# Layer-boundary scheduling of the weight-split look-ahead on the Scalar and Vector queues, and a finer input wait for the dense FFN's first tile

A Trainium2 kernel in raw Bass, reviewed for correctness before it was run.

## The reference

~~~python
import jax, jax.numpy as jnp
from jax import lax
import numpy as np
D_MODEL = 1024
BATCH = 1
SEQ = 256
DEPTH = 2
CHUNK = 64
N_HEADS = 16
N_KV_HEADS = 4
HEAD_DIM = 64
WINDOW = 128
WINDOW_CHUNKS = WINDOW // CHUNK
BAND = WINDOW_CHUNKS * CHUNK
CONV_DIM = 512
CONV_WIDTH = 31
D_FF = 2816
N_EXPERTS = 8
TOP_K = 2
D_FF_EXPERT = 3584
ALPHA = (2.0 * DEPTH) ** 0.25
BETA = (8.0 * DEPTH) ** -0.25
LN_EPS = 1e-5
Q_DIM = N_HEADS * HEAD_DIM
KV_DIM = N_KV_HEADS * HEAD_DIM
IN_DIM = Q_DIM + 2 * KV_DIM + 2 * CONV_DIM + 2 * D_MODEL
N_DENSE = (DEPTH + 1) // 2
N_MOE = DEPTH // 2
MASK_VALUE = -1e30
kernel_name = "hybrid_conformer_swa_sink_moe_trunk"
def layer_norm(x, g, b):
    xf = x.astype(jnp.float32)
    mu = jnp.mean(xf, axis=-1, keepdims=True)
    var = jnp.mean(jnp.square(xf - mu), axis=-1, keepdims=True)
    y = (xf - mu) * lax.rsqrt(var + LN_EPS)
    return (y * g.astype(jnp.float32) + b.astype(jnp.float32)).astype(x.dtype)
def conformer_conv(u, dw_w, dw_b, ln_g, ln_b, w_out):
    a, g = jnp.split(u, 2, axis=-1)
    z = a * jax.nn.sigmoid(g)
    z = lax.conv_general_dilated(
        z, dw_w[:, None, :].astype(z.dtype), window_strides=(1,),
        padding=[(CONV_WIDTH - 1, 0)],
        dimension_numbers=('NWC', 'WIO', 'NWC'),
        feature_group_count=CONV_DIM) + dw_b
    z = jax.nn.silu(layer_norm(z, ln_g, ln_b))
    return z @ w_out
def band_chunks(t, nc):
    b = t.shape[0]
    tc = t.reshape(b, nc, CHUNK, N_KV_HEADS, HEAD_DIM)
    parts = [jnp.pad(tc, ((0, 0), (w, 0), (0, 0), (0, 0), (0, 0)))[:, :nc]
             for w in range(WINDOW_CHUNKS - 1, 0, -1)] + [tc]
    return jnp.concatenate(parts, axis=2)
def window_sink_attention(q, k, v, sinks):
    b, s, _ = q.shape
    nc = s // CHUNK
    grp = N_HEADS // N_KV_HEADS
    qc = q.reshape(b, nc, CHUNK, N_KV_HEADS, grp, HEAD_DIM)
    kb = band_chunks(k.reshape(b, s, N_KV_HEADS, HEAD_DIM), nc)
    vb = band_chunks(v.reshape(b, s, N_KV_HEADS, HEAD_DIM), nc)
    scores = jnp.einsum('bnqhgd,bnkhd->bnhgqk', qc, kb).astype(jnp.float32) * (HEAD_DIM ** -0.5)
    chunk_idx = jnp.arange(nc, dtype=jnp.int32)[:, None]
    q_pos = chunk_idx * CHUNK + jnp.arange(CHUNK, dtype=jnp.int32)[None, :]
    k_pos = chunk_idx * CHUNK + jnp.arange(BAND, dtype=jnp.int32)[None, :] - (WINDOW_CHUNKS - 1) * CHUNK
    dist = jnp.abs(q_pos[:, :, None] - k_pos[:, None, :]).astype(jnp.float32)
    slopes = 2.0 ** (-8.0 * jnp.arange(1, N_HEADS + 1, dtype=jnp.float32) / N_HEADS)
    slopes = slopes.reshape(N_KV_HEADS, grp)
    scores = scores - slopes[None, None, :, :, None, None] * dist[None, :, None, None, :, :]
    valid = (k_pos >= 0)[None, :, None, None, None, :]
    scores = jnp.where(valid, scores, MASK_VALUE)
    sink = sinks.astype(jnp.float32).reshape(N_KV_HEADS, grp)[None, None, :, :, None]
    m = jnp.maximum(jnp.max(scores, axis=-1), sink)
    p = jnp.exp(scores - m[..., None])
    denom = jnp.sum(p, axis=-1) + jnp.exp(sink - m)
    probs = (p / denom[..., None]).astype(vb.dtype)
    out = jnp.einsum('bnhgqk,bnkhd->bnqhgd', probs, vb)
    return out.reshape(b, s, Q_DIM)
def swiglu(h, w1, w3, w2):
    return (jax.nn.silu(h @ w1) * (h @ w3)) @ w2
def moe_swiglu(h, w_router, w1, w3, w2):
    b, s, d = h.shape
    t = h.reshape(b * s, d)
    logits = (t @ w_router).astype(jnp.float32)
    top_v, top_i = lax.top_k(logits, TOP_K)
    top_w = jax.nn.softmax(top_v, axis=-1)
    gates = jnp.sum(jax.nn.one_hot(top_i, N_EXPERTS, dtype=jnp.float32) * top_w[..., None], axis=1)
    out = jnp.zeros_like(t)
    for e in range(N_EXPERTS):
        out = out + gates[:, e:e + 1].astype(t.dtype) * swiglu(t, w1[e], w3[e], w2[e])
    return out.reshape(b, s, d)
def setup_inputs(seed: int = 0) -> dict:
    key = jax.random.key(seed)
    ks = jax.random.split(key, 24)
    f32 = jnp.float32
    D = D_MODEL
    def nrm(k, shape, std):
        return jax.random.normal(k, shape, f32) * std
    x = nrm(ks[0], (BATCH, SEQ, D), 1.0)
    c = nrm(ks[1], (BATCH, D), 1.0)
    w_ada = nrm(ks[2], (DEPTH, D, 6 * D), 0.5 * D ** -0.5)
    gate_offset = jnp.tile(jnp.concatenate([jnp.zeros((2 * D,), f32), jnp.ones((D,), f32)]), 2)
    b_ada = nrm(ks[3], (DEPTH, 6 * D), 0.02) + gate_offset
    col_scale = jnp.concatenate([jnp.ones((Q_DIM + KV_DIM,), f32), jnp.full((KV_DIM,), BETA, f32),
                                 jnp.ones((2 * CONV_DIM + 2 * D,), f32)])
    w_in = nrm(ks[4], (DEPTH, D, IN_DIM), D ** -0.5) * col_scale
    conv_dw_w = nrm(ks[5], (DEPTH, CONV_WIDTH, CONV_DIM), CONV_WIDTH ** -0.5)
    conv_dw_b = nrm(ks[6], (DEPTH, CONV_DIM), 0.02)
    conv_ln_g = 1.0 + nrm(ks[7], (DEPTH, CONV_DIM), 0.02)
    conv_ln_b = nrm(ks[8], (DEPTH, CONV_DIM), 0.02)
    w_conv_out = nrm(ks[9], (DEPTH, CONV_DIM, D), CONV_DIM ** -0.5)
    w_attn_out = nrm(ks[10], (DEPTH, Q_DIM, D), Q_DIM ** -0.5)
    attn_sinks = nrm(ks[11], (DEPTH, N_HEADS), 0.5)
    w_o = nrm(ks[12], (DEPTH, D, D), BETA * D ** -0.5)
    post_ln_g = 1.0 + nrm(ks[13], (DEPTH, 2, D), 0.02)
    post_ln_b = nrm(ks[14], (DEPTH, 2, D), 0.02)
    ffn_w1 = nrm(ks[15], (N_DENSE, D, D_FF), D ** -0.5)
    ffn_w3 = nrm(ks[16], (N_DENSE, D, D_FF), D ** -0.5)
    ffn_w2 = nrm(ks[17], (N_DENSE, D_FF, D), BETA * D_FF ** -0.5)
    moe_router = nrm(ks[18], (N_MOE, D, N_EXPERTS), D ** -0.5)
    moe_w1 = nrm(ks[19], (N_MOE, N_EXPERTS, D, D_FF_EXPERT), D ** -0.5)
    moe_w3 = nrm(ks[20], (N_MOE, N_EXPERTS, D, D_FF_EXPERT), D ** -0.5)
    moe_w2 = nrm(ks[21], (N_MOE, N_EXPERTS, D_FF_EXPERT, D), BETA * D_FF_EXPERT ** -0.5)
    return {"x": x, "c": c, "w_ada": w_ada, "b_ada": b_ada, "w_in": w_in,
            "conv_dw_w": conv_dw_w, "conv_dw_b": conv_dw_b, "conv_ln_g": conv_ln_g, "conv_ln_b": conv_ln_b,
            "w_conv_out": w_conv_out, "w_attn_out": w_attn_out, "attn_sinks": attn_sinks, "w_o": w_o,
            "post_ln_g": post_ln_g, "post_ln_b": post_ln_b,
            "ffn_w1": ffn_w1, "ffn_w3": ffn_w3, "ffn_w2": ffn_w2,
            "moe_router": moe_router, "moe_w1": moe_w1, "moe_w3": moe_w3, "moe_w2": moe_w2}
def reference(x, c, w_ada, b_ada, w_in, conv_dw_w, conv_dw_b, conv_ln_g, conv_ln_b,
              w_conv_out, w_attn_out, attn_sinks, w_o, post_ln_g, post_ln_b,
              ffn_w1, ffn_w3, ffn_w2, moe_router, moe_w1, moe_w3, moe_w2):
    splits = [Q_DIM, Q_DIM + KV_DIM, Q_DIM + 2 * KV_DIM, Q_DIM + 2 * KV_DIM + 2 * CONV_DIM,
              Q_DIM + 2 * KV_DIM + 2 * CONV_DIM + D_MODEL]
    c_act = jax.nn.silu(c)
    for l in range(DEPTH):
        mod = (c_act @ w_ada[l] + b_ada[l])[:, None, :]
        sh1, sc1, g1, sh2, sc2, g2 = jnp.split(mod, 6, axis=-1)
        h = x * (1.0 + sc1) + sh1
        proj = h @ w_in[l]
        q, k, v, u, gate_a, gate_b = jnp.split(proj, splits, axis=-1)
        y_conv = conformer_conv(u, conv_dw_w[l], conv_dw_b[l], conv_ln_g[l], conv_ln_b[l], w_conv_out[l])
        y_attn = window_sink_attention(q, k, v, attn_sinks[l]) @ w_attn_out[l]
        merged = jax.nn.sigmoid(gate_a) * y_conv + jax.nn.sigmoid(gate_b) * y_attn
        y = merged @ w_o[l]
        x = layer_norm(ALPHA * x + g1 * y, post_ln_g[l, 0], post_ln_b[l, 0])
        h = x * (1.0 + sc2) + sh2
        if l % 2 == 0:
            i = l // 2
            y = swiglu(h, ffn_w1[i], ffn_w3[i], ffn_w2[i])
        else:
            i = l // 2
            y = moe_swiglu(h, moe_router[i], moe_w1[i], moe_w3[i], moe_w2[i])
        x = layer_norm(ALPHA * x + g2 * y, post_ln_g[l, 1], post_ln_b[l, 1])
    return x
_drawn_inputs = setup_inputs
def setup_inputs(seed=0):
    import zlib
    import numpy as np
    out = dict(_drawn_inputs(seed))
    spreads = {}
    factors = {'conv_dw_b': 4.455, 'conv_ln_g': 8.0, 'conv_ln_b': 5.363, 'attn_sinks': 8.0}
    for name, (base, spread) in spreads.items():
        noise = np.random.default_rng([zlib.crc32(name.encode()), seed]).standard_normal(out[name].shape)
        drawn = base * np.exp(spread * noise) if base else spread * noise
        out[name] = __import__('jax').numpy.asarray(drawn.astype(out[name].dtype))
    for name, factor in factors.items():
        out[name] = (out[name] * factor).astype(out[name].dtype)
    return out
~~~

## The kernel before

This version passed the check below.

Parts that the change does not touch are left out, as marked.

~~~python
from contextlib import ExitStack
import concourse.bass as bass
from concourse import mybir
F32 = mybir.dt.float32
F32R = mybir.dt.float32r
I32 = mybir.dt.int32
ALU = mybir.AluOpType
ACT = mybir.ActivationFunctionType
AX = mybir.AxisListType
P = 128
D = 1024
KB = D // P
S = 256
TB = S // P
DEPTH = 2
HEADS, KV_HEADS, HD = 16, 4, 64
GRP = HEADS // KV_HEADS
CHUNK = 64
CONV = 512
CB = CONV // P
TAPS = 31
PAD = TAPS - 1
DFF = 2816
FT = 256
NFT = DFF // FT
E = 8
DFFE = 3584
ET = 512
NET = DFFE // ET
ALPHA = (2.0 * DEPTH) ** 0.25
EPS = 1e-5
FAR = -1e38
SLOTS = 7
GRAIN = 2048
AHEAD = 3
ITEM_GRAINS = 6 * NET
TAPS_STEP = 9
MAX_ITEMS = E + 3
C_BADA, C_LNG, C_LNB, C_C, C_CG, C_CB, C_DWB, C_DW = 0, 96, 128, 160, 168, 176, 184, 256
def mixing_steps(l):
    ada = [(0, i) for i in range(4, 10)] if l == 0 else [(1, 6), (1, 7)]
    main = [("u", l, 0), ("u", l, 1), ("kv", l, 0), ("q", l, 0), ("scores", l, 0), ("q", l, 1),
            ("scores", l, 1), ("probsT", l, 0), ("gate", l, 0), ("pv", l, 0),
            ("scores", l, 2), ("probsT", l, 1), ("gate", l, 1), ("pv", l, 1),
            ("scores", l, 3), ("probsT", l, 2), ("gate", l, 2), ("pv", l, 2),
            ("probsT", l, 3), ("gate", l, 3), ("pv", l, 3), ("convT", l, 0), ("attn_out", l, 0),
            ("normT", l, 0), ("attn_out", l, 1), ("gains", 2 * l, 0), ("conv_out", l, 0),
            ("w_o", l, 0), ("w_o", l, 1)]
    out = []
    for n, step in enumerate(main):
        fill = ada and step[0] in ("u", "kv", "q", "gate") and n >= 2
        if fill:
            al, ai = ada.pop(0)
            out += [("ada", al, ai), step, ("ada_cols", al, ai)]
        else:
            out.append(step)
    assert not ada
    return out
def all_steps():
    steps = []
    for i in range(4):
        steps += [("ada", 0, i), ("ada_cols", 0, i)]
    steps += [("turn", 0, 0)] + mixing_steps(0)
    steps += [("ada", 0, 10), ("ada", 0, 11), ("ada_cols", 0, 10), ("turn", 1, 0), ("ada_cols", 0, 11)]
    steps += [("ffn_up", 0, 0), ("ffn_up", 0, 1), ("ffn_down", 0, 0)]
    for f in range(2, NFT):
        if f < 6:
            steps += [("ada", 1, f - 2), ("ffn_up", 0, f), ("ada_cols", 1, f - 2), ("ffn_down", 0, f - 1)]
        else:
            steps += [("ffn_up", 0, f), ("ffn_down", 0, f - 1)]
    steps += [("gains", 1, 0), ("ffn_down", 0, NFT - 1)]
    steps += [("ada", 1, 4), ("ada", 1, 5), ("ada_cols", 1, 4), ("turn", 2, 0), ("ada_cols", 1, 5)]
    steps += mixing_steps(1)
    steps += [("ada", 1, 8), ("ada", 1, 9), ("ada_cols", 1, 8), ("ada_cols", 1, 9), ("turn", 3, 0),
              ("router", 1, 0), ("ada", 1, 10), ("ranks", 1, 0), ("ada", 1, 11), ("ada_cols", 1, 10),
              ("ada_cols", 1, 11)]
    return steps
NORMALISE_IN = {("q", 1): 0, ("gate", 0): 1, ("gate", 1): 2, ("gate", 2): 3}
SPLIT_STEPS = ("u", "q", "kv", "gate", "conv_out", "attn_out", "w_o", "ffn_up", "ffn_down")
def granules(steps):
    load = []
    for kind, l, i in steps:
        if kind == "ada" or kind in SPLIT_STEPS:
            load += [(kind, l, i, g) for g in range(1 if kind == "ffn_down" else 2)]
    return load
def up_at(f):
    return 0 if f == 0 else 6 * f - 2
def down_at(f):
    return 6 * f + 8 if f < NET - 1 else ITEM_GRAINS - 2
def trunk(nc, x, c, w_ada, b_ada, w_in, conv_dw_w, conv_dw_b, conv_ln_g, conv_ln_b, w_conv_out,
          w_attn_out, attn_sinks, w_o, post_ln_g, post_ln_b, ffn_w1, ffn_w3, ffn_w2, moe_router,
          moe_w1, moe_w3, moe_w2, out):
    steps = all_steps()
    load = granules(steps)
    ring_no = {g: n for n, g in enumerate(load)}
    split_no = {g: n for n, g in enumerate(g for g in load if g[0] != "ada")}
    ada_no = {g: n for n, g in enumerate(g for g in load if g[0] == "ada")}
    R0, K0 = len(load), len(split_no)
    def landed(n):
        return n % SLOTS, 16 * (n // SLOTS + 1)
    with ExitStack() as ctx:
        def sb(name, shape, dt=F32):
            return ctx.enter_context(nc.sbuf_tensor(name, shape, dt))
        def sem(name):
            return ctx.enter_context(nc.semaphore(name))
        ring = sb("ring", [P, SLOTS, GRAIN])
        w_hi = sb("w_hi", [P, AHEAD, GRAIN], F32R)
        w_lo = sb("w_lo", [P, AHEAD, GRAIN], F32R)
        in_hi = sb("in_hi", [P, KB, S], F32R)
# ... lines 110 to 115 left out
        cols = sb("cols", [P, 512])
        mod_raw = sb("mod_raw", [P, DEPTH, 48])
        scale_c = sb("scale_c", [P, 4, KB])
        shift_c = sb("shift_c", [P, 4, KB])
# ... lines 120 to 127 left out
        c_act = sb("c_act", [P, KB])
        sinks = sb("sinks", [P, DEPTH * HEADS])
        w_router = sb("w_router", [P, KB, E])
        extra_no = sb("extra_no", [P, MAX_ITEMS - E, E])
# ... lines 132 to 145 left out
        ps = ctx.enter_context(nc.psum_tensor("ps", [P, 8, 512], F32))
# ... lines 147 to 323 left out
        def _(pe):
# ... lines 325 to 377 left out
            def turn_stream(s, _):
# ... lines 379 to 383 left out
                for j in range(4):
                    b = take(("turn", s, j), (hT_dve if j % 2 else hT_act, 4 * s + 2 * (j // 2) + 2))
                    for kb in (2 * j, 2 * j + 1):
                        for t in range(TB):
# ... lines 388 to 391 left out
            def input_ready(l, kind, kb):
                if kind == "u":
                    pe.wait_ge(in_lo_ready, 8 * l + kb // 2 + 1)
                if kind == "attn_out":
                    pe.wait_ge(oT_ready, 4 * l + kb // 2 + 1)
            def project(kind, freed_by, act=layer_in):
                def run(l, i):
                    banks = [take((kind, l, i, h), freed_by(l, i, h)) for h in range(2)]
                    for g in range(2):
                        w = split((kind, l, i, g))
                        for j in range(4):
                            for k in range(4):
                                if j == 0:
                                    input_ready(l, kind, 4 * g + k)
                                mm = product(ps[:, banks[j // 2], block(j % 2, S)], w, (whole, k, block(j)),
                                             act, (whole, 4 * g + k),
                                             start=(g == 0 and k == 0 and j % 2 == 0), stop=(g == 1 and k == 3))
                            if kind == "attn_out" and g == 1 and j == 1:
                                mm.then_inc(attn_bank, 1)
                        mm.then_inc(wts_used, 1)
                return run
            def kv(l, _):
                bk = take(("kv", l, 0), (kv_ready, 5 * l + 4))
                bv = take(("kv", l, 1), (kv_ready, 5 * l + 5))
                for g in range(2):
                    w = split(("kv", l, 0, g))
                    for j in range(2):
                        for k in range(4):
                            first, last = g == 0 and k == 0 and j == 0, g == 1 and k == 3
                            product(ps[:, bk, block(j, S)], w, (whole, k, block(j)), layer_in, (whole, 4 * g + k),
                                    start=first, stop=last)
                            mm = product(ps[:, bv, block(j, S)], layer_in, (whole, 4 * g + k, block(j)),
                                         w, (whole, k, slice(256, 512)), start=first, stop=last)
                    mm.then_inc(wts_used, 1)
            def scores(l, g):
                if g == 0:
                    pe.wait_ge(kv_ready, 5 * (l + 1))
                if g % 2 == 0:
                    pe.wait_ge(q_ready, 4 * l + g + 2)
                for i in range(GRP):
                    h = GRP * g + i
                    half = HD * (h % 2)
                    b = take(("scores", l, g, i), (biased, 16 * l + h + 1))
                    for t in range(TB):
                        mm = nc.tensor.matmul(ps[:, b, S * t:S * t + S],
# ... lines 437 to 465 left out
            def norm_turn(l, _):
                pe.wait_ge(zn_ready, 2 * (l + 1))
                for j in range(2):
# ... lines 469 to 474 left out
                    mm.then_inc(normT_done, 1)
            def conv_out(l, _):
                banks = [take(("conv_out", l, j), (gated_conv, 4 * l + j + 1)) for j in range(4)]
                for g in range(2):
                    pe.wait_ge(zT_lo_ready, 2 * l + g + 1)
                    w = split(("conv_out", l, 0, g))
                    for j in range(8):
                        for k in range(2):
                            mm = product(ps[:, banks[j // 2], block(j % 2, S)], w, (whole, k, block(j)),
                                         layer_in, (whole, 2 * g + k),
                                         start=(g == 0 and k == 0 and j % 2 == 0), stop=(g == 1 and k == 1))
                        if g == 1 and j % 2 and j < 7:
                            mm.then_inc(conv_bank, 1)
                    mm.then_inc(wts_used, 1)
            def attn_out(l, i):
                project("attn_out", lambda l, i, h: (gated_attn, 4 * l + 2 * i + h + 1), inner)(l, i)
            def out_proj(l, i):
                banks = [take(("y", 2 * l, t, i), (y_gained, 8 * l + 2 * i + t + 1)) for t in range(TB)]
                for g in range(2):
                    w = split(("w_o", l, i, g))
                    for t in range(TB):
                        for k in range(4):
                            if i == 0 and t == 0:
                                pe.wait_ge(mg_lo_ready, 4 * l + (4 * g + k) // 2 + 1)
                            mm = product(ps[:, banks[t], :], layer_in, (whole, merged_at(4 * g + k), block(t)),
                                         w, (whole, k), start=(g == 0 and k == 0), stop=(g == 1 and k == 3))
                        if g == 1 and t == 0:
                            mm.then_inc(y_part, 1)
                    mm.then_inc(wts_used, 1)
            def spread_gains(s, _):
                pe.wait_ge(diag_ready, s + 1)
                for h in range(2):
                    b = take(("gains", s, h), (gains_ready, 2 * s + h + 1))
                    mm = nc.tensor.matmul(ps[:, b, :], ones[:, :], lnbuf[:, 512 * h:512 * h + 512],
                                          start=True, stop=True)
                mm.then_inc(gains_done, 1)
            def ffn_up(l, f):
                if f == 0:
                    pe.wait_ge(in_lo_ready, 8)
                for h in range(2):
                    b = take(("ffn_up", f, h), (hid_ready, f + 1))
                    w = split(("ffn_up", 0, f, h))
                    for j in range(2):
                        for kb in range(KB):
                            mm = product(ps[:, b, block(j, S)], w, (whole, kb, block(j)), layer_in, (whole, kb),
                                         start=(kb == 0), stop=(kb == KB - 1))
                    mm.then_inc(wts_used, 1)
            def ffn_down(l, f):
                w = split(("ffn_down", 0, f, 0))
                if f == 0:
                    for h in range(2):
                        for t in range(TB):
                            take(("y", 1, t, h), (y_gained, 4 + 2 * h + t + 1), 4 + 2 * t + h)
                pe.wait_ge(hid_lo_ready, f + 1)
                for h in range(2):
                    for t in range(TB):
                        for j in range(2):
                            mm = product(ps[:, 4 + 2 * t + h, :], inner, (whole, 2 * (f % 2) + j, block(t)),
                                         w, (whole, j, block(h, 512)),
                                         start=(f == 0 and j == 0), stop=(f == NFT - 1 and j == 1))
                        if f == NFT - 1 and (h, t) != (1, 1):
                            mm.then_inc(y_part, 1)
                mm.then_inc(wts_used, 1)
            def router(l, _):
                pe.wait_ge(router_in, 16)
                pe.wait_ge(hT_act, 16)
                pe.wait_ge(hT_dve, 16)
                b = take(("router", 0), (mask_ready, 1))
                for t in range(TB):
                    for kb in range(KB):
                        mm = nc.tensor.matmul(ps[:, b, block(t, E)], hT[:, kb, block(t)], w_router[:, kb, :],
                                              start=(kb == 0), stop=(kb == KB - 1))
                mm.then_inc(router_done, 1)
            def ranks(l, _):
                pe.wait_ge(mask_ready, 1)
# ... lines 550 to 555 left out
                nc.tensor.matmul(ps[:, b, 2 * E:3 * E], ones[:, :], m1, start=False, stop=True)\
                    .then_inc(ranks_done, 1)
            do = {"ada": ada, "ada_cols": ada_cols, "turn": turn_stream,
                  "u": project("u", lambda l, i, h: (z_ready, 2 * l + h + 1)),
                  "q": project("q", lambda l, i, h: (q_ready, 4 * l + 2 * i + h + 1)),
                  "gate": project("gate", lambda l, i, h: (gate_ready, 8 * l + 2 * i + h + 1)),
                  "kv": kv, "scores": scores, "probsT": probs_turn, "pv": pv, "convT": conv_turn,
                  "normT": norm_turn, "conv_out": conv_out, "attn_out": attn_out, "w_o": out_proj,
                  "gains": spread_gains, "ffn_up": ffn_up, "ffn_down": ffn_down, "router": router,
                  "ranks": ranks}
            for kind, l, i in steps:
                if kind == "ffn_up" and i == 0:
                    turn[0], size[0] = 0, 4
                if kind == "turn":
                    turn[0], size[0] = 0, 8
                do[kind](l, i)
            for b in range(8):
                if holder[b] is not None:
# ... lines 574 to 583 left out
            gather(1)
            turn[0] = 3
            spread_gains(3, 0)
            pe.sem_inc(putT_done, 1)
            pe.sem_inc(scatter_done, 1)
            n_items = pe.value_load(items_i[0:1, 0:1], min_val=E, max_val=MAX_ITEMS)
            with pe.Fori(0, n_items) as it:
# ... lines 591 to 594 left out
                def up(f, halves=(0, 1)):
                    for h in halves:
                        for g in range(2):
                            w = item_split(up_at(f) + 2 * h + g, 4)
                            for k in range(4):
                                mm = product(ps[:, h, :], (hTi_hi, hTi_lo), (whole, 4 * g + k), w, (whole, k),
                                             start=(g == 0 and k == 0), stop=(g == 1 and k == 3))
                            mm.then_inc(wts_used, 1)
                def turn_hidden(f):
                    pe.wait_ge(hid_ready, it * NET + (NFT + f + 1))
                    for j in range(4):
                        mm = nc.tensor.transpose(ps[:, 2, block(j)], hid[:, block(j)], ident[:, :])
                    mm.then_inc(hidT_done, 1)
                def down(f):
                    pe.wait_ge(hid_lo_ready, it * NET + (NFT + f + 1))
                    if f == 0:
                        pe.wait_ge(y_item_ready, it * 2 + 1)
                        pe.wait_ge(gains_ready, 8)
                    for g in range(2):
                        w = item_split(down_at(f) + g, 2)
                        for h in range(2):
                            for k in range(2):
                                mm = product(ps[:, 3 + h, :], (hidT_hi, hidT_lo), (whole, block(2 * g + k)),
                                             w, (whole, k, block(h, 512)),
                                             start=(f == 0 and g == 0 and k == 0),
                                             stop=(f == NET - 1 and g == 1 and k == 1))
                        mm.then_inc(wts_used, 1)
                pe.wait_ge(hTi_lo_ready, it + 1)
                for f in range(NET):
                    up(f, (1,) if f == 1 else (0, 1))
                    if f == 0:
# ... lines 626 to 629 left out
                        mm.then_inc(putT_done, 1)
                        pe.wait_ge(silu_ready, it * NET + (NFT + 1))
                        up(1, (0,))
                    else:
# ... lines 634 to 647 left out
        def _(act):
# ... lines 649 to 659 left out
            split_order = [g for g in load if g[0] != "ada"]
            def high(k):
                slot, value = landed(R0 + k - K0 if k >= K0 else ring_no[split_order[k]])
                act.wait_ge(slot_in[slot], value)
# ... lines 664 to 676 left out
            def turn_stream(s, _):
                act.wait_ge(scales_ready, s + 1)
                for j in range(4):
                    if j % 2 == 0:
                        act.wait_ge(turn_done, 4 * s + j + 1)
                        for kb in (2 * j, 2 * j + 1):
                            nc.scalar.activation(hT[:, kb, :], ps[:, bank_of[("turn", s, j)], S * (kb % 2):S * (kb % 2) + S],
                                                 ACT.Identity, bias=shift_c[:, s, kb:kb + 1],
                                                 scale=scale_c[:, s, kb:kb + 1]).then_inc(hT_act, 1)
# ... lines 686 to 701 left out
            def kv(l, _):
# ... lines 703 to 708 left out
                nc.scalar.copy(v_tok.rearrange("p a b -> p (a b)"), ps[:, bank_of[("kv", l, 1)], :])\
                    .then_inc(kv_ready, 1)
            def gate(l, i):
                weights_done(("gate", l, i))
                for h in range(2):
                    kb = 4 * i + 2 * h
                    nc.scalar.activation(gT[:, kb:kb + 2, :].rearrange("p a b -> p (a b)"),
                                         ps[:, bank_of[("gate", l, i, h)], :], ACT.Sigmoid).then_inc(gate_ready, 1)
            def scores(l, g):
                n = 4 * l + g
                pr = probs_of[g % 2]
# ... lines 720 to 729 left out
            def probs_turn(l, g):
                n = 4 * l + g
                for i in range(GRP):
                    act.wait_ge(probsT_done, 4 * n + i + 1)
                    if i == 0 and n:
                        act.wait_ge(pv_done, n)
                    nc.scalar.copy(pT[:, i, :], ps[:, bank_of[("probsT", l, g, i)], 0:3 * P]).then_inc(pT_ready, 1)
# ... lines 737 to 744 left out
            def norm_turn(l, _):
                for j in range(2):
# ... lines 747 to 752 left out
                    nc.scalar.copy(in_hi[:, 2 * j:2 * j + 2, :], zT[:, 2 * j:2 * j + 2, :]).then_inc(zT_hi_ready, 1)
            def conv_out(l, _):
                for j in range(4):
                    act.wait_ge(merged, 4 * l + j + 1)
# ... lines 757 to 763 left out
                    nc.scalar.copy(gains[:, 512 * h:512 * h + 512], ps[:, bank_of[("gains", s, h)], :])\
                        .then_inc(gains_ready, 1)
            def residual(s):
                for t in range(TB):
                    act.wait_ge(var_ready, 2 * s + t + 1)
                    nc.scalar.activation(sd[:, t:t + 1], mv[:, t, 1:2], ACT.Sqrt, bias=epsc[:, 0:1]).then_inc(sd_ready, 1)
            def out_proj(l, i):
                if i == 1:
                    residual(2 * l)
            def ffn_up(l, f):
                weights_done(("ffn_up", 0, f))
                if f >= 2:
                    act.wait_ge(hid_ready, f - 1)
                nc.scalar.activation(gated_d[:, f % 2, :], ps[:, bank_of[("ffn_up", f, 0)], :], ACT.Silu)\
                    .then_inc(silu_ready, 1)
                act.wait_ge(hid_ready, f + 1)
                if f >= 2:
                    weights_done(("ffn_down", 0, f - 2))
                nc.scalar.copy(mid_hi[:, 2 * (f % 2):2 * (f % 2) + 2, :].rearrange("p a b -> p (a b)"),
                               hid_d[:, f % 2, :]).then_inc(hid_hi_ready, 1)
            def ffn_down(l, f):
                if f == NFT - 1:
                    residual(1)
            def router(l, _):
                act.wait_ge(gap_ready, 1)
                nc.scalar.activation(route[:, 11, 0:2], route[:, 9, 0:2], ACT.Exp).then_inc(gap_exp, 1)
            do = {"ada": ada, "ada_cols": ada_cols, "turn": turn_stream, "u": u, "q": q, "kv": kv,
                  "gate": gate, "scores": scores, "probsT": probs_turn, "pv": pv, "convT": conv_turn,
                  "normT": norm_turn, "conv_out": conv_out, "gains": spread_gains, "w_o": out_proj,
                  "ffn_up": ffn_up, "ffn_down": ffn_down, "router": router}
            for kind, l, i in steps:
                mine = [k for g, k in split_no.items() if g[:3] == (kind, l, i) and k + AHEAD < K0]
                if (kind, i) in NORMALISE_IN:
                    normalise(l, NORMALISE_IN[kind, i])
                for k in mine[:-1]:
                    high(k + AHEAD)
                if kind in do:
                    do[kind](l, i)
                for k in mine[-1:] if (kind, l) != ("turn", 0) else range(-AHEAD, 0):
                    high(k + AHEAD)
                if (kind, l, i) == ("ada_cols", 1, 11):
                    for k in range(K0, K0 + AHEAD):
                        high(k)
            def gathered():
                for j in range(4):
                    nc.scalar.activation(hTi[:, j, :], ps[:, 5, P * j:P * j + P], ACT.Identity,
                                         bias=shift_c[:, 3, j:j + 1], scale=scale_c[:, 3, j:j + 1]).then_inc(hTi_ready, 1)
            act.sem_inc(y_item_ready, 1)
            act.wait_ge(gather_done, 1)
            gathered()
            act.wait_ge(hTi_ready, 8)
            nc.scalar.copy(hTi_hi, hTi).then_inc(hTi_hi_ready, 1)
            spread_gains(3, 0)
            nc.scalar.activation(mod_part[:, 0:KB], c_act[:, :], ACT.Silu)
            n_items = act.value_load(items_i[0:1, 0:1], min_val=E, max_val=MAX_ITEMS)
            with act.Fori(0, n_items) as it:
                def item_high(j):
                    slot, value = landed(R0 + j)
                    act.wait_ge(slot_in[slot], it * (16 * ITEM_GRAINS // SLOTS) + value)
                    act.wait_ge(wts_used, it * ITEM_GRAINS + (K0 + j - AHEAD + 1))
                    nc.scalar.copy(w_hi[:, (K0 + j) % AHEAD, :], ring[:, slot, :]).then_inc(hi_ready, 1)
                for f in range(NET):
                    for g in range(1 if f == 1 else 0, 3):
                        item_high(up_at(f) + g + AHEAD)
                    act.wait_ge(wts_used, it * ITEM_GRAINS + (K0 + up_at(f) + 4))
                    act.wait_ge(hid_ready, it * NET + (NFT + f))
                    nc.scalar.activation(gated, ps[:, 0, :], ACT.Silu).then_inc(silu_ready, 1)
                    item_high(up_at(f) + 3 + AHEAD)
                    if f == 0:
                        act.wait_ge(putT_done, it + 2)
                        act.wait_ge(scatter_done, it * 4 + 1)
# ... lines 835 to 852 left out
        def _(dve):
# ... lines 854 to 877 left out
            def turn_stream(s, _):
                dve.wait_ge(scales_ready, s + 1)
                for j in range(4):
                    if j % 2:
                        dve.wait_ge(turn_done, 4 * s + j + 1)
                        for kb in (2 * j, 2 * j + 1):
                            nc.vector.tensor_scalar(hT[:, kb, :], ps[:, bank_of[("turn", s, j)], S * (kb % 2):S * (kb % 2) + S],
                                                    scale_c[:, s, kb:kb + 1], shift_c[:, s, kb:kb + 1],
                                                    ALU.mult, ALU.add).then_inc(hT_dve, 1)
                for j in range(4):
                    dve.wait_ge(in_hi_ready, 4 * s + j + 1)
                    v = slice(2 * j, 2 * j + 2)
                    nc.vector.tensor_tensor(in_lo[:, v, :], hT[:, v, :], in_hi[:, v, :].bitcast(F32),
                                            ALU.subtract).then_inc(in_lo_ready, 1)
            def u(l, i):
                if i == 0:
# ... lines 894 to 901 left out
            def taps(l, a, z):
                base = CB * TAPS * l
                for n in range(a, z):
# ... lines 905 to 915 left out
                    ins.then_inc(conv_step, 1)
            def scores(l, g):
                n = 4 * l + g
                pr = probs_of[g % 2]
                if l == 0 and g == 0:
                    dve.wait_ge(sinks_in, 16)
                for i in range(GRP):
                    h = GRP * g + i
                    dve.wait_ge(scores_done, 16 * l + h + 1)
                    if i == 0 and n >= 2:
                        dve.wait_ge(probsT_done, 4 * (n - 1))
                    if i == 0 and l and g == 0:
                        dve.wait_ge(x_ready, 4)
                    slope = 2.0 ** (-8.0 * (h + 1) / HEADS)
                    nc.vector.scalar_tensor_tensor(out=pr[:, 2 * i:2 * i + 2, :].rearrange("p a b -> p (a b)"),
                                                   in0=nd, scalar=slope,
                                                   in1=ps[:, bank_of[("scores", l, g, i)], :],
                                                   op0=ALU.mult, op1=ALU.add).then_inc(biased, 1)
                dve.wait_ge(biased, 4 * (n + 1))
# ... lines 935 to 986 left out
            def merged_low(l, j):
                dve.wait_ge(mg_hi_ready, 4 * l + j + 1)
                to = merged_at(2 * j)
                nc.vector.tensor_tensor(in_lo[:, to:to + 2, :], gT[:, 2 * j:2 * j + 2, :],
                                        in_hi[:, to:to + 2, :].bitcast(F32), ALU.subtract).then_inc(mg_lo_ready, 1)
            def conv_out(l, _):
                for j in range(4):
                    if j < 3:
# ... lines 995 to 1031 left out
            def out_proj(l, i):
                add_y(2 * l, i, ((y_part, 5 * l + i + 1), (wts_used, used(("w_o", l, i)))))
                if i == 1:
                    normalise_x(2 * l)
            def ffn_up(l, f):
# ... lines 1037 to 1044 left out
                nc.vector.tensor_tensor(mid_lo[:, v, :].rearrange("p a b -> p (a b)"), hid_d[:, f % 2, :],
                                        mid_hi[:, v, :].bitcast(F32).rearrange("p a b -> p (a b)"),
                                        ALU.subtract).then_inc(hid_lo_ready, 1)
            def ffn_down(l, f):
                if f == NFT - 1:
                    add_y(1, 0, ((y_part, 3), (y_part, 4)))
                    add_y(1, 1, ((y_part, 5), (wts_used, used(("ffn_down", 0, NFT - 1)))))
                    normalise_x(1)
            def router(l, _):
# ... lines 1054 to 1082 left out
            def ranks(l, _):
# ... lines 1084 to 1092 left out
                place(0)
                big, ahead, upto = prefix[:, 0, E:], route[:, 2, 0:E], prefix[:, 1, E:]
                link(nc.vector.tensor_scalar(big, bank[:, 2 * E:3 * E], float(P), None, ALU.is_gt))
                for n, (src, to) in enumerate(((0, 1), (1, 2), (2, 1))):
                    link(nc.vector.tensor_tensor(prefix[:, to, E:], prefix[:, src, E:],
                                                 prefix[:, src, E - 2 ** n:2 * E - 2 ** n], ALU.add))
                link(nc.vector.tensor_tensor(ahead, upto, big, ALU.subtract))
                link(nc.vector.tensor_scalar(items_f[:, 0:1], upto[:, E - 1:E], float(E), None, ALU.add))
                M = MAX_ITEMS - E
                each = lambda v: v.unsqueeze(1).to_broadcast([P, M, E])
                link(nc.vector.tensor_tensor(extra_of[:, :, :], each(ahead), extra_no[:, :, :], ALU.is_equal))
                link(nc.vector.tensor_tensor(extra_of[:, :, :], extra_of[:, :, :], each(big), ALU.mult))
                link(nc.vector.tensor_tensor(extra[:, 0], extra_of[:, :, :], each(e_idx), ALU.mult))
                link(nc.vector.tensor_reduce(items_f[:, 1:1 + M], extra[:, 0], AX.X, ALU.add))
                for row, to in ((1, item_pos), (14, item_gate)):
                    for t in range(TB):
                        link(nc.vector.tensor_tensor(extra[:, t], extra_of[:, :, :],
                                                     each(route[:, row, E * t:E * t + E]), ALU.mult))
                        link(nc.vector.tensor_reduce(to[:, t, E:MAX_ITEMS], extra[:, t], AX.X, ALU.add))
                link(nc.vector.tensor_scalar(item_pos[:, :, E:MAX_ITEMS], item_pos[:, :, E:MAX_ITEMS], -float(P),
                                             None, ALU.add))
                nc.vector.tensor_copy(items_i[:, :], items_f[:, :]).then_inc(items_ready, 1)
            def place(col):
                for t in range(TB):
                    nc.vector.tensor_scalar(put[:, t, :], slot_no, item_pos[:, t, bass.ds(col, 1)] if not isinstance(col, int)
                                            else item_pos[:, t, col:col + 1], None, ALU.is_equal).then_inc(put_ready, 1)
            do = {"turn": turn_stream, "u": u, "scores": scores, "pv": pv,
                  "convT": conv_turn, "normT": norm_turn, "attn_out": attn_out, "conv_out": conv_out,
                  "w_o": out_proj, "ffn_up": ffn_up, "ffn_down": ffn_down, "router": router, "ranks": ranks}
            tap, held = [0], None
            for kind, l, i in steps:
                mine = [k for g, k in split_no.items() if g[:3] == (kind, l, i) and k + AHEAD < K0]
                def ahead(k, kind=kind, l=l, i=i, mine=mine):
                    if kind in ("kv", "q", "gate"):
                        n = min(tap[0] + TAPS_STEP, CB * TAPS)
                        taps(l, tap[0], n)
                        tap[0] = n
                    low(k + AHEAD)
                if (kind, i) in NORMALISE_IN:
                    one_over_sum(l, NORMALISE_IN[kind, i])
                for k in mine[:-1]:
                    ahead(k)
                if kind in do:
                    do[kind](l, i)
                last = mine[-1:] if (kind, l) != ("turn", 0) else range(-AHEAD, 0)
                if (kind, i) in (("q", 0), ("q", 1), ("gate", 0), ("gate", 1)):
                    held = last, ahead
                    continue
                for k in last:
                    ahead(k)
                if kind == "scores" and held:
                    for k in held[0]:
                        held[1](k)
                    held = None
                if kind == "w_o":
                    assert tap[0] in (0, CB * TAPS)
                    tap[0] = 0
            def gathered():
                for j in range(4, 8):
                    nc.vector.tensor_scalar(hTi[:, j, :], ps[:, 6, P * (j - 4):P * (j - 4) + P],
                                            scale_c[:, 3, j:j + 1], shift_c[:, 3, j:j + 1],
                                            ALU.mult, ALU.add).then_inc(hTi_ready, 1)
            def gathered_low():
                nc.vector.tensor_tensor(hTi_lo, hTi, hTi_hi.bitcast(F32), ALU.subtract).then_inc(hTi_lo_ready, 1)
            low(K0)
            low(K0 + 1)
            dve.wait_ge(gather_done, 1)
            gathered()
            dve.wait_ge(hTi_hi_ready, 1)
            gathered_low()
            low(K0 + 2)
            n_items = dve.value_load(items_i[0:1, 0:1], min_val=E, max_val=MAX_ITEMS)
            with dve.Fori(0, n_items) as it:
                def item_low(j):
                    slot = (R0 + j) % SLOTS
                    n = (K0 + j) % AHEAD
                    dve.wait_ge(hi_ready, it * ITEM_GRAINS + (K0 + j + 1))
                    nc.vector.tensor_tensor(w_lo[:, n, :], ring[:, slot, :], w_hi[:, n, :].bitcast(F32),
                                            ALU.subtract).then_inc(lo_ready, 1)
                dve.wait_ge(gather_done, it + 1)
                place(it + 1)
                dve.wait_ge(putT_done, it + 1)
                for t in range(TB):
# ... lines 1176 to 1178 left out
                for f in range(NET):
                    for g in range(1 if f == 1 else 0, 3):
                        item_low(up_at(f) + g + AHEAD)
                    dve.wait_ge(wts_used, it * ITEM_GRAINS + (K0 + up_at(f) + 4))
                    dve.wait_ge(silu_ready, it * NET + (NFT + f + 1))
                    if f:
                        dve.wait_ge(hidT_done, it * NET + f)
# ... lines 1186 to 1189 left out
                    else:
                        for g in range(2):
                            item_low(down_at(f - 1) + g + AHEAD)
                    dve.wait_ge(hid_hi_ready, it * NET + (NFT + f + 1))
                    nc.vector.tensor_tensor(hidT_lo, ps[:, 2, :], hidT_hi.bitcast(F32), ALU.subtract)\
                        .then_inc(hid_lo_ready, 1)
# ... lines 1196 to 1361 left out
_INS = ['x', 'c', 'w_ada', 'b_ada', 'w_in', 'conv_dw_w', 'conv_dw_b', 'conv_ln_g', 'conv_ln_b', 'w_conv_out',
        'w_attn_out', 'attn_sinks', 'w_o', 'post_ln_g', 'post_ln_b', 'ffn_w1', 'ffn_w3', 'ffn_w2', 'moe_router',
        'moe_w1', 'moe_w3', 'moe_w2']
_OUTS = [((1, 256, 1024), 'float32')]
def kernel(**inputs):
# ... lines 1367 to 1372 left out
    for name in _INS:
        a = _np.ascontiguousarray(inputs[name])
        arrays[f"in_{name}_dram"] = a
        args.append(nc.dram_tensor(f"in_{name}_dram", a.shape, _mybir.dt.from_np(a.dtype), kind="ExternalInput").ap())
    for i, (shape, dtype) in enumerate(_OUTS):
        dt = _mybir.dt.from_np(_np.dtype(dtype))
        args.append(nc.dram_tensor(f"out_{i}_dram", shape, dt, kind="ExternalOutput").ap())
# ... lines 1380 to 1384 left out
~~~

## The change

The change shortens the serial stretch at layer boundaries. After `("w_o", 0, 1)` and the last `ffn_down`, ACT and DVE postpone the next weight split until the following `turn` has produced the layer input. DVE also runs its `conv_out` merge ahead of that step's splits. On the PE, `ffn_up` now starts on the first pair of input blocks as soon as they are split, rather than waiting for all eight.

~~~diff
--- before.py
+++ after.py
@@ -75,8 +75,10 @@
               ("router", 1, 0), ("ada", 1, 10), ("ranks", 1, 0), ("ada", 1, 11), ("ada_cols", 1, 10),
               ("ada_cols", 1, 11)]
     return steps
 NORMALISE_IN = {("q", 1): 0, ("gate", 0): 1, ("gate", 1): 2, ("gate", 2): 3}
+HOLD = {("w_o", 0, 1): "turn", ("ffn_down", 0, NFT - 1): "turn"}
+HOLD_VECTOR = {**HOLD, **{(kind, l, i): "scores" for l in range(DEPTH) for kind in ("q", "gate") for i in range(2)}}
 SPLIT_STEPS = ("u", "q", "kv", "gate", "conv_out", "attn_out", "w_o", "ffn_up", "ffn_down")
 def granules(steps):
     load = []
     for kind, l, i in steps:
@@ -508,15 +510,15 @@
                     mm = nc.tensor.matmul(ps[:, b, :], ones[:, :], lnbuf[:, 512 * h:512 * h + 512],
                                           start=True, stop=True)
                 mm.then_inc(gains_done, 1)
             def ffn_up(l, f):
-                if f == 0:
-                    pe.wait_ge(in_lo_ready, 8)
                 for h in range(2):
                     b = take(("ffn_up", f, h), (hid_ready, f + 1))
                     w = split(("ffn_up", 0, f, h))
                     for j in range(2):
                         for kb in range(KB):
+                            if (f, h, j) == (0, 0, 0):
+                                pe.wait_ge(in_lo_ready, 4 + kb // 2 + 1)
                             mm = product(ps[:, b, block(j, S)], w, (whole, kb, block(j)), layer_in, (whole, kb),
                                          start=(kb == 0), stop=(kb == KB - 1))
                     mm.then_inc(wts_used, 1)
             def ffn_down(l, f):
@@ -790,18 +792,27 @@
             do = {"ada": ada, "ada_cols": ada_cols, "turn": turn_stream, "u": u, "q": q, "kv": kv,
                   "gate": gate, "scores": scores, "probsT": probs_turn, "pv": pv, "convT": conv_turn,
                   "normT": norm_turn, "conv_out": conv_out, "gains": spread_gains, "w_o": out_proj,
                   "ffn_up": ffn_up, "ffn_down": ffn_down, "router": router}
+            held = ()
             for kind, l, i in steps:
                 mine = [k for g, k in split_no.items() if g[:3] == (kind, l, i) and k + AHEAD < K0]
                 if (kind, i) in NORMALISE_IN:
                     normalise(l, NORMALISE_IN[kind, i])
                 for k in mine[:-1]:
                     high(k + AHEAD)
                 if kind in do:
                     do[kind](l, i)
-                for k in mine[-1:] if (kind, l) != ("turn", 0) else range(-AHEAD, 0):
+                last = mine[-1:] if (kind, l) != ("turn", 0) else range(-AHEAD, 0)
+                if (kind, l, i) in HOLD:
+                    held = last
+                    continue
+                for k in last:
                     high(k + AHEAD)
+                if held and kind == "turn":
+                    for k in held:
+                        high(k + AHEAD)
+                    held = ()
                 if (kind, l, i) == ("ada_cols", 1, 11):
                     for k in range(K0, K0 + AHEAD):
                         high(k)
             def gathered():
@@ -1129,21 +1140,23 @@
                         tap[0] = n
                     low(k + AHEAD)
                 if (kind, i) in NORMALISE_IN:
                     one_over_sum(l, NORMALISE_IN[kind, i])
+                if kind == "conv_out":
+                    do[kind](l, i)
                 for k in mine[:-1]:
                     ahead(k)
-                if kind in do:
+                if kind in do and kind != "conv_out":
                     do[kind](l, i)
                 last = mine[-1:] if (kind, l) != ("turn", 0) else range(-AHEAD, 0)
-                if (kind, i) in (("q", 0), ("q", 1), ("gate", 0), ("gate", 1)):
-                    held = last, ahead
+                if (kind, l, i) in HOLD_VECTOR:
+                    held = HOLD_VECTOR[kind, l, i], last, ahead
                     continue
                 for k in last:
                     ahead(k)
-                if kind == "scores" and held:
-                    for k in held[0]:
-                        held[1](k)
+                if held and kind == held[0]:
+                    for k in held[1]:
+                        held[2](k)
                     held = None
                 if kind == "w_o":
                     assert tap[0] in (0, CB * TAPS)
                     tap[0] = 0
~~~

## The check

The check is the build for the chip, then a run in the instruction-level simulator with its race detector on. The run must end, and the outputs must be finite and agree with the reference within bounds. The ways it can end:

A. it passes
B. a data race: two accesses to the same memory (SBUF, PSUM or DRAM) that nothing orders, a PSUM bank conflict among them
C. a semaphore race: a wait that different increments can meet, or an increment or clear that is not ordered with a wait and can change what the wait sees
D. deadlock or hang: instructions wait on each other for ever, whether the build finds the cycle, the simulator stops, or the run times out
E. NaN or inf turns up in an output or on the way
F. wrong values: finite, but they differ from the reference by more than the check allows
G. a read of memory that was never written or still holds another tile's data, or an access out of bounds
H. the build refuses the kernel: no space, an operand or instruction that the hardware rules do not allow, or a check of the builder such as low-precision accumulation
I. the chip stops the program with an error

## The review, before the run

**1. `ffn_up` wait counts.**
- `in_lo_ready` rises by one per block pair in DVE's `turn_stream`, four per stream. Stream 0 gives 1 to 4 and stream 1 gives 5 to 8.
- `4 + kb // 2 + 1` therefore waits for 5, 5, 6, 6, 7, 7, 8, 8, and increment 5+j covers blocks `2j:2j+2`.
- DVE waits `in_hi_ready` at `4 * s + j + 1` before each subtract, so the high half is covered too. `u` already uses this scheme.
- The value 8 is reached within (h, j) = (0, 0), so j=1, h=1 and later tiles need no further wait.
- Bank reuse does not rest on the removed wait. `take` carries `(hT_dve if j % 2 else hT_act, ...)` for the turn banks.

**2. Order of splits.** `hi_ready` and `lo_ready` are counted, so granules must stay in order.
- Let k be `w_o(0,1,1)`. The held granule is k+3, `ffn_up(0,1,0)`.
- The steps up to `turn 1` are only `ada` and `ada_cols`, which own no split granules, so nothing overtakes it.
- After `ffn_down(0,10)` the held granule is `u(1,1,0)`, again with only `ada` steps before `turn 2`.
- On both engines `turn` with s≥1 has an empty `last`, and the held list is then drained and reset.
- DVE's q and gate entries still drain at the next `scores`. None is overwritten first.

**3. Deadlock through held splits.**
- `ffn_up(0,0)` needs k+1 and k+2. Both are split before the hold: k+1 at the end of `w_o(0,0)`, k+2 before `do` in `w_o(0,1)`.
- Ring: with `w_o(0,1,0)` at n0, the four ada granules are n0+2..n0+5 and the held one is n0+8. It reuses the slot of n0+1, which is already split.
- Its own slot blocks only n0+15, `ffn_down(0,1)`, which is needed well after the turn.
- At the other boundary, `u(1,1,0)` is m+7 and reuses the slot of `ffn_down(0,10)`. The ada granules m+1..m+4 reuse slots split long before.

**4. Lost transitive ordering.** The held `high` waited on `wts_used`, which also ordered the PE's reads of `in_hi` before the turn overwrote them.
- The turn still waits `turn_done`, from transposes behind `w_o` on the PE. TensorE matmuls complete in program order, as the Trainium skill's "TensorE: Matmul & The Clock Gate" states.
- There is also an explicit chain. DVE's `add_y` is given `(wts_used, used(("w_o", l, i)))`, and ACT's `residual` waits `var_ready`, incremented downstream.
- The ffn boundary has the same chain through `used(("ffn_down", 0, NFT - 1))`.
- `turn 3` already ran with no split after `w_o(1,1)`, because `mine` is empty there.
- `in_lo` is written only after `in_hi_ready`, hence after ACT passed `turn_done`.

**5. DVE `conv_out` before its splits.** This deserves the least trust, because part of its body is not shown.
- With conv granules k0 and k0+1, the delayed lows are k0+3 = `w_o(l,0,1)` and k0+4.
- PE `conv_out` needs lows k0 and k0+1, done during the `attn_out` steps. Low k0+2, `w_o(l,0,0)`, is done after `attn_out(l,1)`.
- ACT issues `high(k0 + 3)` before its own `conv_out`. That needs only `wts_used` ≥ k0+1 and a landed slot (seven back is `attn_out(l,0,0)`), so DVE's wait on `mg_hi_ready` can be met.
- PE `w_o` group 1 stalls until low k0+3, but `conv_out` has no visible wait on `w_o`.
- The old low implied conv group 0 was done. The first `conv_bank` increment comes in group 1, so it is stronger on the PE side.
- On the ACT side only completion of the `gains` copy is lost. The lows still precede `out_proj`, where gains are used.

**6. Smaller points.**
- `continue` skips the tap assertion for `w_o(0,1)`, but `w_o(0,0)` has already reset `tap[0]`. `w_o(1,*)` is not held.
- Closure defaults keep `kind="w_o"` or `"ffn_down"`, so a held `ahead` runs no taps.
- `NFT` and `DEPTH` are defined above `HOLD`.
- The arithmetic, operands, shapes and start flags are unchanged.

Chances: A 91%, B 3%, C 1%, D 3%, E 0.3%, F 0.7%, G 0.4%, H 0.5%, I 0.1%.

Forecast: A

## The result

The version passed the check.

## Which parts matter

Each of these was run through the same check:

- the change without its part at lines 512 to 513 (from `if f == 0:`) of the kernel before: passed the check
- the change without its part at lines 519 to 519 (from `mm = product(ps[:, b, block(j, S)], w, (whole, kb, block(j)), layer_in`) of the kernel before: failed with a data race ("RaceCondition: Single-core race (core 0) / READ(in_hi) without proper synchronization with prior op WRITE(in_hi) which is Activation instruction #194, but this READ is only synchronized with Activation instructions through #193. / Prior Instruction I-6211 : ACT TensorCopy wait:S[hT_act]>=6 out=[dt.float32r@in_hi_set:[[2048, 128], [1, 512]]] in=[dt.float32@arena_set+5752:[[13432, 128], [1, 512]]]  update:S[in_hi_ready]++1")

## Why

The version passed the check. The two runs with a part left out concern only `ffn_up`, so that place is settled best. The other places rest on the full pass plus reading.

**The finer wait in `ffn_up`.**
- The old code held the whole tile at `pe.wait_ge(in_lo_ready, 8)`. The new code waits `pe.wait_ge(in_lo_ready, 4 + kb // 2 + 1)` before each product of the tile's first output block, (f, h, j) = (0, 0, 0).
- DVE's `turn_stream` raises `in_lo_ready` once per pair of blocks. Stream 0 takes it to 4, and stream 1 takes it through 5, 6, 7 and 8. The waits for `kb` 0 to 7 are 5, 5, 6, 6, 7, 7, 8, 8, so each product waits for its own pair.
- The same wait covers `in_hi`. DVE passes `dve.wait_ge(in_hi_ready, 4 * s + j + 1)` before the subtract that raises `in_lo_ready`, so ACT's write comes before DVE's increment, which comes before the PE's read.
- The value 8 is reached inside (h, j) = (0, 0). The products of j = 1, h = 1 and later tiles follow it in PE order.

**What the runs say about it.**
- Keeping the old wait beside the new ones passed. Removing the old line is therefore not needed for correctness, and the finer waits do no harm.
- Leaving out the finer wait while the old one was gone failed with a race on `in_hi`. The unordered write is an ACT copy with `wait:S[hT_act]>=6`.
- `hT_act` gains four per stream, two per even j. So 6 is reached after j = 0 of stream 1, and the copy belongs to the stream that feeds this tile.
- The read was "only synchronized with Activation instructions through #193", one short of the copy. The remaining waits on the PE, for banks and weight splits, do not cover this copy.
- A nearby slip would be to leave out the base of 4. Waits for 1 to 4 are already met by stream 0, so they would order nothing in stream 1. Not run.

**The held splits.**
- After `("w_o", 0, 1)` the held granule is `ffn_up(0,1,0)`. After the last `ffn_down` it is `u(1,1,0)`. Only `ada`, `ada_cols` and `turn` steps lie before the release, and they own no split granules, so the counted order of `hi_ready` and `lo_ready` is kept.
- Neither granule is needed by the first projection after the turn. `ffn_up(0,0)` uses the two granules before the first, and `u(1,0)` uses the two before the second. Those four are split before the hold.
- Holding one granule more would make `ffn_up(0,0,1)` or `u(1,0,1)` late. Granules held past the step that reads them could stop the PE. Not run.
- The turn's overwrite of `in_hi` no longer follows the held split's wait on `wts_used`; the split before it waits for one granule less. It still follows `act.wait_ge(turn_done, 4 * s + j + 1)`, and `add_y` is given `(wts_used, used(("w_o", l, i)))` before the normalisation. Some code on this chain is left out above, and no run removed any part of it.

**`conv_out` before its splits on DVE.**
- The delayed low is the third granule after this step's first, counting that one as zero: `w_o(l,0,1)`. The low of its successor already came after `conv_out` in the old order. The lows for `conv_out` itself and for `w_o(l,0,0)` are done during the `attn_out` steps.
- ACT's first look-ahead copy there needs the first conv granule used and its own granule landed. The PE can therefore finish `conv_out` while DVE is in its merge.
- The full version passed with this order. No run restored the old order or moved another split.

**Not settled.** The runs do not separate the two holds from each other or from the `conv_out` move. They do not show which chain the detector accepted for the overwrite of `in_hi`, nor whether any of this saves time.

## On a chip

The simulator pass does not show that the reordering shortens the layer boundary on a chip, because no timing run is shown. The ordering should carry over in so far as the increments are attached to the producing instructions with `.then_inc`; the Trainium skill's "PSUM — Partial Sum Buffer" says that such updates fire when the instruction completes. No run on a chip is shown.

## The review in hindsight

The forecast of A was right. The deciding step is in section 1: "`4 + kb // 2 + 1` therefore waits for 5, 5, 6, 6, 7, 7, 8, 8, and increment 5+j covers blocks `2j:2j+2`", followed by the note that DVE waits `in_hi_ready` first, "so the high half is covered too". The run without the finer wait failed on exactly that high half, with an ACT write of `in_hi`. The transitive step from ACT through DVE to the PE is thus the one that carries the ordering.

The remark that 8 is reached within (h, j) = (0, 0) also holds, since the full version passed with no later wait.

One weakness is in emphasis. The review closed section 1 without saying that no other wait orders the first tile's reads of the split activations after the turn's writes, and gave the least trust to `conv_out`. The removed `if f == 0:` wait already pointed to this: the splits that `ffn_up(0,0)` needs precede the turn, so the weight waits cannot cover it. No run tested the `conv_out` move alone, so that ranking is neither confirmed nor refuted.

The granule counts in sections 2 and 3 stand on a recount. Section 5 counts one delayed low too many: the low of k0+4 was the step's last and followed `conv_out` before the change too. The account in section 4 of the surviving chains is plausible, but no run isolates it.

## What to carry to other kernels

When one coarse wait is replaced by a wait per block, list every buffer that the coarse wait ordered, including those covered only through another engine's wait. Here a wait on `in_lo_ready` also orders `in_hi`, and dropping it races on `in_hi` first. Check that each new threshold starts above what earlier uses of the counter have already reached, and that each block's threshold is passed before any code that reads that block without a wait. Waits on banks or on weights whose increments come before the activations' writes do not stand in for a wait on the activations.
